# Token mixer, attention, Hyena operator and two mixture-of-experts layers

A Trainium2 kernel in Tile, and a series of changes to it. Each change is traced through the code, then its result is given.

The kernel runs a token mixer, a projection with layer norm, attention, a first expert layer over 16 experts, a Hyena operator and a second expert layer on 512 rows of width 1024. Many weights arrive by DMA in `w` staging tiles and `split` turns each into a high and a low float32r half, written by the scalar engine and by a second engine, in a `wh` tile of pool `W` or `V` or in part of a `big` tile; `mm` then sums three products per pair. Matmul results go to PSUM under the tags `ps`, `pt` and `pb`, two slots each; a `pb` tile is two banks, so the tags take 2 + 2 + 4 banks, all eight that the Trainium skill's page "PSUM — Partial Sum Buffer" gives. Semaphores come from the scheduler: a tile gets its slot at its first write and gives it back after its last reader, so loads run ahead of the matmuls as far as slots allow.

## The inputs

The reference program's inputs, by name, type and shape:

~~~text
x: float32 [1, 512, 1024]
mem: float32 [1, 256, 1024]
w_in: float32 [1, 1024, 2568]
b_i: float32 [1, 4]
b_f: float32 [1, 4]
conv_qk: float32 [1, 4, 1024]
head_norm_g: float32 [1, 512]
pool_w: float32 [1, 4, 128, 128]
pool_scale: float32 [1, 512]
w_mix_out: float32 [1, 1024, 1024]
ln_mix_g: float32 [1, 1024]
ln_mix_b: float32 [1, 1024]
w_xq: float32 [1, 1024, 1024]
w_xkv: float32 [1, 1024, 2048]
w_xo: float32 [1, 1024, 1024]
ln_x_g: float32 [1, 1024]
ln_x_b: float32 [1, 1024]
router_w: float32 [1024, 16]
router_bias: float32 [16]
w_gate: float32 [1, 16, 1024, 256]
w_up: float32 [1, 16, 1024, 256]
w_down: float32 [1, 16, 256, 1024]
ln_moe_g: float32 [1, 1024]
ln_moe_b: float32 [1, 1024]
c_2: float32 [1, 1024]
ctx_2: float32 [1, 256, 1024]
c_ctx_2: float32 [1024]
mod_w_2: float32 [1, 1024, 6144]
mod_b_2: float32 [1, 6144]
ln_g_2: float32 [1, 2, 1024]
ln_b_2: float32 [1, 2, 1024]
moe_router_2: float32 [1, 1024, 16]
moe_w1_2: float32 [1, 16, 1024, 2048]
moe_w3_2: float32 [1, 16, 1024, 2048]
moe_w2_2: float32 [1, 16, 2048, 1024]
hy_w_in_2: float32 [1, 1024, 3072]
hy_b_in_2: float32 [1, 3072]
hy_conv_w_2: float32 [1, 3, 3072]
hy_conv_b_2: float32 [1, 3072]
hy_f_w1_2: float32 [1, 33, 64]
hy_f_b1_2: float32 [1, 64]
hy_f_freq_2: float32 [1, 64]
hy_f_w2_2: float32 [1, 2, 64, 64]
hy_f_b2_2: float32 [1, 2, 64]
hy_f_w3_2: float32 [1, 64, 4096]
hy_f_bias_2: float32 [1, 2, 1024]
hy_w_out_2: float32 [1, 1024, 1024]
hy_b_out_2: float32 [1, 1024]
rw_mu_2: float32 [0, 6, 1024]
rw_wr_2: float32 [0, 1024, 1024]
rw_wk_2: float32 [0, 1024, 1024]
rw_wv_2: float32 [0, 1024, 1024]
rw_w0_2: float32 [0, 2, 1024]
rw_w1_2: float32 [0, 2, 1024, 64]
rw_w2_2: float32 [0, 2, 64, 1024]
rw_a0_2: float32 [0, 2, 1024]
rw_a1_2: float32 [0, 2, 1024, 64]
rw_a2_2: float32 [0, 2, 64, 1024]
rw_kk_2: float32 [0, 1024]
rw_ka_2: float32 [0, 1024]
rw_g1_2: float32 [0, 1024, 160]
rw_g2_2: float32 [0, 160, 1024]
rw_rk_2: float32 [0, 1024]
rw_gn_g_2: float32 [0, 1024]
rw_gn_b_2: float32 [0, 1024]
rw_wo_2: float32 [0, 1024, 1024]
fn_wo_2: float32 [0, 1024, 1024]
fn_bo_2: float32 [0, 1024]
~~~

## The kernel

This version passes the check below. Parts that the changes do not touch are left out, as marked.

~~~python
import math
from contextlib import contextmanager, nullcontext
import numpy as np
import concourse.bass as bass
import concourse.tile as tile
from concourse import mybir
F32 = mybir.dt.float32
F32R = mybir.dt.float32r
BF16 = mybir.dt.bfloat16
I32 = mybir.dt.int32
AF = mybir.ActivationFunctionType
ALU = mybir.AluOpType
AX = mybir.AxisListType
PSUM = bass.MemoryType.PSUM
DRAM = bass.MemoryType.DRAM
P = 128
S = 512
D = 1024
E = 16
NS = 64
CAP = 128
ALPHA = 2.0 ** 0.25
A1 = ()
DN = 4
TE = 13
A2 = (0,)
PERM = np.concatenate([np.arange(256), np.arange(511, 255, -1)])
def _cols(w, n=P):
    k, m = w.shape
    return w.reshape(k // P, P, m // n, n).transpose(2, 1, 0, 3)
def _rows(w, kk=2, n=512):
    k, m = w.shape
    return w.reshape(k // P // kk, kk, P, m // n, n).transpose(3, 0, 2, 1, 4).reshape(-1, P, kk, n)
def _pc(v):
    return v.reshape(-1, P).T
def _pad_cols(w, n):
    k, m = w.shape
    z = np.zeros((P, k // P, n), np.float32)
    z[:, :, :m] = w.reshape(k // P, P, m).transpose(1, 0, 2)
    return z
def _constants():
    c = {}
    c["ident"] = np.eye(P)
    c["tri"] = np.triu(np.ones((P, P)), 1)
    sg = np.zeros((P, 2, 4))
    sr = np.zeros((P, 16))
    for g in range(4):
        for h in range(4):
            sg[32 * g + h, 0, h] = 1
            sg[32 * g + 4 + h, 1, h] = 1
        for e in range(E):
            sr[32 * g + e, e] = 1
    c["sg"], c["sr"] = sg, sr
    sh = np.zeros((4, 4, P))
    for h in range(4):
        sh[h, h] = 1
    c["sh"] = sh
# ... lines 58 to 63 left out
    q = np.tile(np.arange(gw), rows).astype(np.float64)
# ... lines 65 to 108 left out
    eb[:, 2] = np.tile([4.0, 3.0, 2.0, 1.0], 4)
# ... lines 110 to 112 left out
def layout(i):
# ... lines 114 to 143 left out
    o["modb"] = g["mod_b_2"]
    o["wh"] = _cols(g["hy_w_in_2"][0])
    o["hbc"] = np.stack([_pc(g["hy_b_in_2"][0]), _pc(g["hy_conv_b_2"][0])]
                        + [_pc(g["hy_conv_w_2"][0, t]) for t in range(3)], 2)
# ... lines 148 to 162 left out
    def __init__(self, h, l):
        self.h, self.l = h, l
    def __getitem__(self, i):
        return Sp(self.h[i], self.l[i])
class Halves:
    def __init__(self, parts):
        self.parts = parts
    def __getitem__(self, i):
        return self.parts[i[1] // 4][(i[0], i[1] % 4) + tuple(i[2:])]
class Builder:
    def __init__(self, tc, T, out, dbg=None, upto=99):
        self.tc, self.nc, self.T, self.out = tc, tc.nc, T, out
        self.dbg, self.upto = dbg or {}, upto
        self.nev = 0
    def dump(self, name, ap):
        if name in self.dbg:
            self.nc.gpsimd.dma_start(self.dbg[name], ap)
    def cst(self, name, shape=None, src=None, eng=None):
        src = self.T[name] if src is None else src
        t = self.C.tile(list(src.shape) if shape is None else shape, F32, name="c_" + name, tag="c_" + name)
        (eng or self.nc.sync).dma_start(t, src)
        return t
    def mm(self, ps, a, b, first=True, last=True, skip=False):
        te = self.nc.tensor
        if isinstance(a, Sp):
            te.matmul(ps, a.h, b.h, start=first, stop=False, skip_group_check=skip)
            te.matmul(ps, a.h, b.l, start=False, stop=False, skip_group_check=skip)
            self.lastmm = te.matmul(ps, a.l, b.h, start=False, stop=last, skip_group_check=skip)
        else:
            te.matmul(ps, a, b, start=first, stop=last, skip_group_check=skip)
    def split(self, f, d, lo_eng=None, hi_eng=None):
        nc = self.nc
        if hi_eng is None:
            nc.scalar.activation(d.h, f, AF.Copy)
        else:
            hi_eng.tensor_copy(d.h, f)
        (lo_eng or nc.gpsimd).tensor_tensor(d.l, f, d.h.bitcast(F32), op=ALU.subtract)
        return d
    def evac_split(self, ps, d):
        self.evac = self.nc.scalar.activation(d.h, ps, AF.Copy)
        self.nc.vector.tensor_tensor(d.l, ps, d.h.bitcast(F32), op=ALU.subtract)
    def stage(self, src, eng=None):
        n = int(np.prod(src.shape[1:]))
        f = self.W.tile([P, 1024], F32, name="w", tag="w", bufs=self.nw)[:, :n]
        (eng or self.nc.sync).dma_start(f.rearrange("p (a b) -> p a b", b=src.shape[2]), src)
        return f
    def load_w(self, src, lo_eng=None, hi_eng=None, extra=None, eng=None, staged=None):
        f = self.stage(src, eng) if staged is None else staged
        n = f.shape[1]
        if extra is not None:
            t = extra
        else:
            self.nld += 1
            p = self.V if self.V and self.nld % 2 else self.W
            t = p.tile([P, 2, 1024], F32R, name="wh", tag="wh", bufs=3)
        r = lambda q: q[:, :n].rearrange("p (a b) -> p a b", b=src.shape[2])
        self.split(f, Sp(t[:, 0, :n], t[:, 1, :n]), lo_eng, hi_eng)
        return Sp(r(t[:, 0]), r(t[:, 1]))
    def load_f(self, src):
        return self.stage(src).rearrange("p (a b) -> p a b", b=src.shape[2])
    def psum(self, shape=None, name="ps"):
        return self.PS.tile(shape or [P, 512], F32, name=name, tag="ps", bufs=2)
    def psumt(self, name="pt"):
        return self.PS.tile([P, 512], F32, name=name, tag="pt", bufs=2)
    def psum2(self, name="pb"):
        return self.PS.tile([P, 2, 512], F32, name=name, tag="pb", bufs=2)
    def big(self, shape, dt=F32, name="A"):
        t = self.A.tile([P, 4128], dt, name=name, tag="A", bufs=self.na)
        n = int(np.prod(shape[1:]))
        v = t[:, :n]
        if len(shape) == 3:
            v = v.rearrange("p (a b) -> p a b", b=shape[2])
        elif len(shape) == 4:
            v = v.rearrange("p (a b c) -> p a b c", b=shape[2], c=shape[3])
        return v
    def bigsp(self, shape, name):
        return Sp(self.big(shape, F32R, name + "h"), self.big(shape, F32R, name + "l"))
    def wide(self, n=1024, name="wide"):
        return self.K.tile([P, 1024], F32, name=name, tag="row", bufs=self.nrow)[:, :n]
    def small(self, shape, name, dt=F32, bufs=4):
        return self.K.tile(shape, dt, name=name, tag=name, bufs=bufs)
    def work(self, n=512, dt=F32, name="wk"):
        t = self.K.tile([P, 520], dt, name=name, tag="wk", bufs=self.nwk)
        return t[:, :n]
    def rowbc(self, src_row, n=1024, eng=None):
        t = self.wide(n, "row")
        (eng or self.nc.sync).dma_start(t, src_row.to_broadcast([P, n]))
        return t
    def rsqrt(self, v, n, tag):
        y = self.small([P, n], tag + "y")
        self.lastpow = self.nc.gpsimd.tensor_tensor(y, v, self.mhalf[:, :n], op=ALU.pow)
        return y
    def ln_stats(self, r, eps):
        vec = self.nc.vector
        st = self.small([P, 2, 6], "lst")
        for h in range(2):
            vec.bn_stats(st[:, h], r[h] if isinstance(r, list) else r[:, h * 512:(h + 1) * 512])
        mv = self.small([P, 2], "lmv")
        vec.bn_aggr(mv, st.rearrange("p a b -> p (a b)"))
        ve = self.small([P, 1], "lve")
        vec.tensor_scalar(ve, mv[:, 1:2], eps, None, op0=ALU.add)
        return mv[:, 0:1], self.rsqrt(ve, 1, "l")
    def ln_stats_act(self, r, eps, junk):
        act, vec = self.nc.scalar, self.nc.vector
        s = self.small([P, 4], "lsa", bufs=2)
        act.activation(junk, r, AF.Copy, accum_out=s[:, 0:1])
        vec.tensor_scalar(s[:, 1:2], s[:, 0:1], 1.0 / D, None, op0=ALU.mult)
        vec.tensor_scalar(s[:, 2:3], s[:, 0:1], -1.0 / D, None, op0=ALU.mult)
        act.activation(junk, r, AF.Square, bias=s[:, 2:3], accum_out=s[:, 3:4])
        ve = self.small([P, 1], "lve")
        vec.tensor_scalar(ve, s[:, 3:4], 1.0 / D, eps, op0=ALU.mult, op1=ALU.add)
        return s[:, 1:2], self.rsqrt(ve, 1, "l")
    def ln_affine(self, r, eps, g, b, out=None, junk=None):
        vec = self.nc.vector
        mu, rs = self.ln_stats(r, eps) if junk is None else self.ln_stats_act(r, eps, junk)
        out = r if out is None else out
        vec.scalar_tensor_tensor(out, r, mu, g, op0=ALU.subtract, op1=ALU.mult)
        return vec.scalar_tensor_tensor(out, out, rs, b, op0=ALU.mult, op1=ALU.add)
    def ln_modulate(self, r, sc, sh, out, spread, sums=False):
        if not spread:
            return self.ln_affine(r, 1e-6, sc, sh, out=out, junk=out if sums else None)
        nc = self.nc
        mu, rs = self.ln_stats_act(r, 1e-6, out) if sums else self.ln_stats(r, 1e-6)
        nm = self.small([P, 1], "nmr")
        nc.vector.scalar_tensor_tensor(nm, mu, -1.0, rs, op0=ALU.mult, op1=ALU.mult)
        nc.scalar.activation(out, r, AF.Identity, bias=nm, scale=rs)
        nc.gpsimd.tensor_tensor(out, out, sc, op=ALU.mult)
        return nc.gpsimd.tensor_tensor(out, out, sh, op=ALU.add)
    def transpose_rows(self, src, j, d, scale=1.0):
        for h in range(2):
            ps = self.psumt()
            for k in range(4):
                c = (4 * h + k) * P
                self.turned = self.nc.tensor.transpose(ps[:, k * P:(k + 1) * P], src[:, c:c + P], self.ident)
            v = ps.rearrange("p (k t) -> p k t", t=P)
            t = slice(j * P, (j + 1) * P)
# ... lines 299 to 304 left out
    def phase(self, name):
        old = self.C
        with self.tc.tile_pool(name="ph" + name, bufs=1, side="right") as self.C:
            yield
        self.C = old
    def run(self):
        from contextlib import ExitStack
        tc, T = self.tc, self.T
        self.nw, self.nwh, self.na, self.nwk, self.nrow = 3, 6, 7, 5, 2
        with ExitStack() as st:
            self.C = st.enter_context(tc.tile_pool(name="C", bufs=1))
            self.K = st.enter_context(tc.tile_pool(name="K", bufs=2))
            self.A = st.enter_context(tc.tile_pool(name="A", bufs=1))
            self.PS = st.enter_context(tc.tile_pool(name="PS", bufs=2, space=PSUM))
            self.Z = st.enter_context(tc.tile_pool(name="Z", bufs=1))
            self.DR = st.enter_context(tc.tile_pool(name="DR", bufs=1, space=DRAM))
            self.setup()
            self.nw, self.nwf, self.V, self.nld = 3, 2, None, 0
            with ExitStack() as st:
                self.W = st.enter_context(tc.tile_pool(name="W", bufs=1))
                with self.phase("F"), tc.tile_pool(name="F", bufs=1) as self.F:
                    self.interleave((self.mixer(), 26), (self.filters(), 150))
                self.V = st.enter_context(tc.tile_pool(name="V", bufs=1))
# ... lines 328 to 355 left out
            if self.upto >= 6:
                with tc.tile_pool(name="W2", bufs=1, reuse_waits="tile") as self.W:
                    self.moe2(xr, hl, sv, af)
    def setup(self):
        nc = self.nc
        self.ident = self.cst("ident")
        self.ones = self.C.tile([P, P], F32, name="ones")
        nc.vector.memset(self.ones, 1.0)
        self.mhalf = self.C.tile([P, 4], F32, name="mhalf")
        nc.vector.memset(self.mhalf, -0.5)
        self.l1c = self.C.tile([P, 16], F32, name="l1c")
        self.hbc = self.cst("hbc")
        self.hw = self.C.tile([P, 24, 4], F32, name="hw")
    def interleave(self, *gens):
        live = [[g, 0.0, float(t)] for g, t in gens]
        while live:
            m = min(live, key=lambda q: q[1] / q[2])
            try:
                m[1] += next(m[0])
            except StopIteration:
                live.remove(m)
    def filters(self):
        nc, T = self.nc, self.T
        vec, act, pool, te = nc.vector, nc.scalar, nc.gpsimd, nc.tensor
        self.kd = self.DR.tile([2, 2, 4, P, 2, 512], F32, name="kd")
        self.kdb = self.DR.tile([2, 2, P, 512], F32, name="kdb")
# ... lines 382 to 409 left out
        ah = self.C.tile([P, 512], F32R, name="ah")
        act.activation(ah[:64], a, AF.Copy)
        vec.tensor_tensor(ah[64:], a, ah[:64].bitcast(F32), op=ALU.subtract)
        a0 = self.C.tile([64, 1], F32, name="a0")
        vec.tensor_copy(a0, a[:, 511:512])
        fkt = self.big([P, 2, 2, 1024], F32R, name="fk")
        for i in range(2):
            f = self.stage(T["fk"][:, 2 * i:2 * i + 2].rearrange("p f c k n -> p (f c) (k n)"))
            self.split(f, Sp(fkt[:, 0, i], fkt[:, 1, i]))
        v5 = lambda t: t.rearrange("p i (f c k n) -> p (i f) c k n", f=2, c=2, k=2)
        fk = Sp(v5(fkt[:, 0]), v5(fkt[:, 1]))
        kbt = self.C.tile([P, 2, 2, P], F32R, name="kb")
        kb = self.split(self.load_f(T["fkb"]), Sp(kbt[:, 0], kbt[:, 1]))
        yield 3
        fl = lambda t: t.rearrange("p a b -> p (a b)")
        for q in range(4):
            o, hf = q // 2, q % 2
            cols = slice(q * 512, (q + 1) * 512)
            bc = self.C.tile([P, 512], F32, name="bc")
            nc.sync.dma_start(bc, T["fbias"][:, cols].to_broadcast([P, 512]))
            h0 = self.C.tile([P, 512], F32, name="h0")
            for u in (1, 0):
# ... lines 432 to 440 left out
                wu = self.C.tile([P, 512], F32, name="wu", tag="fw", bufs=1)
                vec.tensor_tensor(wu, f3[:, 1], f3[:, 0], op=ALU.subtract if u else ALU.add)
                w3 = self.F.tile([P, 2, 512], F32R, name="w3", tag="w3", bufs=1)
# ... lines 444 to 460 left out
                yield 3
                if not u:
                    vec.tensor_tensor(sd[:, 0], sd[:, 0], sd[:, 1], op=ALU.max)
                    vec.tensor_tensor(sd[:, 0, 0:2], sd[:, 0, 0:2], sd[:, 0, 2:4], op=ALU.add)
# ... lines 465 to 494 left out
                if not u:
# ... lines 496 to 498 left out
                    ko = self.C.tile([P, 512], F32, name="kbo", tag="fw", bufs=1)
# ... lines 500 to 514 left out
    def ftile(self):
        return self.F.tile([P, 2, 512], F32, name="wf", tag="wf", bufs=self.nwf)
    def bigf(self, name):
        t = self.big([P, 2, 2048], F32R, name=name)
        v = lambda q: q.rearrange("p (a b c) -> p a b c", a=2, b=2)
        return Sp(v(t[:, 0]), v(t[:, 1]))
    def mixer(self):
# ... lines 522 to 543 left out
        mr = self.C.tile([4, 512], F32, name="mr")
        gc = self.C.tile([P, 4, 64], F32, name="gc")
        pv_ = {}
        def proj(src, name):
            w = self.load_w(src)
            p = self.psum(name=name)
            for k in range(8):
                self.mm(p, w[:, k], x[:, k], k == 0, k == 7)
            return p
# ... lines 553 to 577 left out
        def gates2(gn):
            p = self.psumt("pgt")
            for j in range(4):
                te.transpose(p[:, j * 64:(j + 1) * 64], gn[:, j * P:(j + 1) * P], self.ident[:64, :64])
            vec.tensor_copy(gc, p[:, :256].rearrange("p (j c) -> p j c", c=64))
        def proj_qk(u, h):
            p = proj(T["wqkvo"][4 * u + h], "pqk")
            z = self.work(520, name="z")
            vec.memset(z[:, 0:3], 0.0)
            act.activation(z[:, 3:515], p, AF.Copy)
            cw = conv[:, 4 * u + h]
            ac = self.work(name="ac")
            vec.tensor_scalar(ac, z[:, 0:512], cw[:, 0:1], None, op0=ALU.mult)
            for t in range(1, 4):
                vec.scalar_tensor_tensor(ac, z[:, t:t + 512], cw[:, t:t + 1], ac, op0=ALU.mult, op1=ALU.add)
            act.activation(qk[h % 2][u], ac, AF.Silu)
        def proj_v(h):
            p = proj(T["wqkvo"][8 + h], "pv")
            pv_[h] = self.work(name="vch")
            act.activation(pv_[h], p, AF.Copy)
        def proj_o(h):
            p = proj(T["wqkvo"][12 + h], "po")
            act.activation(sgt[h % 2], p, AF.Tanh, scale=0.5)
            vec.tensor_scalar(sgt[h % 2], sgt[h % 2], 1.0, hng[:, h:h + 1], op0=ALU.add, op1=ALU.mult)
        def head(h):
# ... lines 603 to 611 left out
            for i in range(4):
                n = S - i * P
                e = self.C.tile([P, n], F32, name=f"pp{i}", tag=f"pp{i}", bufs=1)
# ... lines 615 to 626 left out
            nv = self.C.tile([P, 4, 132], F32, name="nv", tag="nv", bufs=1)
# ... lines 628 to 660 left out
        def flip(m, p, s):
            for o, i in ((slice(0, 256), slice(0, 256)), (slice(256, 512), slice(511, 255, -1))):
                if len(s.shape) == 2 and s.shape[1] > 1:
                    vec.tensor_tensor(m[:, o], p[:, i], s[:, i], op=ALU.mult)
                else:
                    vec.tensor_scalar(m[:, o], p[:, i], s, None, op0=ALU.mult)
# ... lines 667 to 685 left out
        def pool_out(g, pw, pl):
            p = self.psumt("ppm")
            self.mm(p, pw, pl)
            flip(mixed[:, 4 + g], p, psc[:, g:g + 1])
        def heads():
            for h in range(4):
                yield from head(h)
        hs, done = heads(), 0
        gn = gates()
        last = None
        for n in range(20):
            h, c = n // 4, n % 4
            if h < 4:
                (lambda: proj_v(h), lambda: proj_qk(0, h), lambda: proj_qk(1, h), lambda: proj_o(h))[c]()
            else:
                cur = (3 - c,) + proj_u(3 - c)
                if last:
                    pool_out(*last)
                last = cur
            yield 1
            if n == 1:
                gates2(gn)
            while done < 1.5 * (n + 1) - 4:
                next(hs, None)
                done += 1
                yield 0.2
        for _ in hs:
            yield 0.5
        pool_out(*last)
        self.dump("mixed", mixed)
    def mix_out(self, xr, x1):
        m, mixed = self.bigsp([P, 8, S], "mix"), self.mixed
        for j in range(4):
            t = slice(j * P, (j + 1) * P)
            self.split(mixed[:, :, t], m[:, :, t], (self.nc.vector, self.nc.gpsimd)[j % 2])
        self.proj_ln(m, self.T["wmix"], xr, 0, x1)
    def load_rows8(self, src, lo_eng=None):
        t = self.big([P, 2, 2, 1024], F32R, name="wx")
        return [[self.load_w(src[4 * n + k], lo_eng, extra=t[:, k] if n == 0 and k < 2 else None) for k in range(4)]
                for n in range(2)]
    def proj(self, a, w, j, name):
        pb = self.psum2(name)
        for n in range(2):
            for k in range(8):
                self.mm(pb[:, n], a[:, k, j * P:(j + 1) * P], w[n][k // 2][:, k % 2], k == 0, k == 7)
        return pb.rearrange("p a b -> p (a b)")
    def proj_ln(self, a, wsrc, xr, ln, d, xs=None):
        vec = self.nc.vector
        w = self.load_rows8(wsrc)
        if ln == 0:
            self.nc.sync.dma_start(xr, self.T["xr"])
        g = self.rowbc(self.T["lnr"][2 * ln:2 * ln + 1])
        b = self.rowbc(self.T["lnr"][2 * ln + 1:2 * ln + 2])
        for j in range(4):
            pb = self.proj(a, w, j, "pb")
            vec.scalar_tensor_tensor(xr[:, j], xr[:, j], ALPHA, pb, op0=ALU.mult, op1=ALU.add)
            self.last = self.ln_affine(xr[:, j], 1e-5, g, b)
            self.transpose_rows(xr[:, j], j, d)
            if xs is not None:
                self.split(xr[:, j], xs[:, j])
    def modulation(self):
        nc, T = self.nc, self.T
        vec, te = nc.vector, nc.tensor
        c = self.small([P, 8], "mc", bufs=1)
        nc.sync.dma_start(c, T["cT"])
        nc.scalar.activation(c, c, AF.Silu)
        self.md = self.DR.tile([6, 4, 256], F32, name="md")
        for i in range(6):
            acc = self.C.tile([P, D], F32, name="macc", tag="macc", bufs=1)
            for k in range(8):
                w = self.C.tile([P, D], F32, name="wm", tag="wm", bufs=2)
                nc.sync.dma_start(w, T["modw"][i, k])
                if k == 0:
                    vec.tensor_scalar(acc, w, c[:, :1], None, op0=ALU.mult)
                else:
                    vec.scalar_tensor_tensor(acc, w, c[:, k:k + 1], acc, op0=ALU.mult, op1=ALU.add)
                if k < 7:
                    yield
            b = self.wide(name="mb")[:1]
            nc.sync.dma_start(b, T["modb"][:, i * D:(i + 1) * D])
            p = self.psumt("pmd")[:, :256]
            for w, lhs in ((acc, self.ones[:, :32]), (b, self.ones[:1, :32])):
                for g in range(4):
                    te.matmul(p[32 * g:32 * g + 32], lhs, w[:, g * 256:(g + 1) * 256], start=w is acc, stop=w is b)
            r = self.work(256, name="ms")
            nc.scalar.activation(r, p, AF.Copy, bias=1.0 if i in (1, 2, 4, 5) else 0.0)
# ... lines 772 to 774 left out
    def mdrow(self, i):
        return self.md[i].rearrange("g c -> (g c)")[None].to_broadcast([P, D])
    def modrow(self, i):
        return self.rowbc(self.mdrow(i))
    def attention(self, x):
# ... lines 780 to 783 left out
        for i in range(2):
            f = self.stage(T["memT"][:, 4 * i:4 * i + 4])
            self.split(f, Sp(mt[:, 0, i], mt[:, 1, i]))
        r8 = lambda t: t.rearrange("p a (k m) -> p (a k) m", k=4)
        mem = Sp(r8(mt[:, 0]), r8(mt[:, 1]))
        kv = self.big([P, 2, 2048], name="kv")
        kT = kv[:, 0].rearrange("p (c m) -> p c m", m=256)
        vm = kv[:, 1].rearrange("p (j c) -> p j c", j=2)
        for ck in range(4):
            p = self.psum(name="pkm").rearrange("p (i m) -> p i m", i=2)
            for i in range(2):
                w = self.load_w(T["wk"][2 * ck + i])
                for k in range(8):
                    self.mm(p[:, i], w[:, k], mem[:, k], k == 0, k == 7)
# ... lines 798 to 801 left out
        for c in range(8):
            w = self.load_w(T["wq"][c])
            p = self.psum(name="pq")
            for k in range(8):
# ... lines 806 to 811 left out
        for it in range(8):
# ... lines 813 to 838 left out
            if it % 2:
                n, b = it // 4, (it // 2) % 2
                if b == 0:
                    wv = [self.load_w(T["wvv"][4 * n + kk]) for kk in range(4)]
                pv = self.psum(name="pvm")
                for k in range(8):
# ... lines 845 to 855 left out
    def moe1(self, xr, xT, xs):
        nc, T, tc = self.nc, self.T, self.tc
        vec, act, te, pool = nc.vector, nc.scalar, nc.tensor, nc.gpsimd
        sm = lambda sh, n, dt=F32: self.C.tile([P] + sh, dt, name=n)
        rw, sr, tri = self.cst("rw"), self.cst("sr"), self.cst("tri")
        gt4, eb, i128 = self.cst("gt4"), self.cst("eb"), self.cst("i128")
        rb = self.C.tile([P, 16], F32, name="rb")
# ... lines 863 to 867 left out
        self.yd = yd = self.DR.tile([E * CAP + 1, D], F32, name="yd")
# ... lines 869 to 901 left out
        vec.tensor_reduce(gx, gs, axis=AX.X, op=ALU.max)
        b4 = lambda a: a[:, :, None].to_broadcast([P, 4, 4])
        tt(gk, gs, b4(gx), op=ALU.is_equal)
        tt(gk, gk, eb[:, 2, :].rearrange("p (j g) -> p j g", g=4), op=ALU.mult)
# ... lines 906 to 943 left out
        def rows_of(pr):
            oh = ohs[:, pr % 2].rearrange("p (j u c) -> p j u c", j=4, u=2)
            eq = tt(oh, i128[:, None, None, :].to_broadcast([P, 4, 2, CAP]),
                    sv[:, :, 2 * pr:2 * pr + 2, None].to_broadcast([P, 4, 2, CAP]), op=ALU.is_equal)
            return oh, self.big([P, 8, 2, 2 * CAP], F32R, name="xe"), pr, eq
        def gates(cur):
# ... lines 950 to 953 left out
            gr = self.C.tile([32, 256], F32, name="gr")
# ... lines 955 to 985 left out
        def up(e, pair):
            xe = pair[1][:, :, :, (e % 2) * CAP:(e % 2 + 1) * CAP]
            w = []
            for i in range(4):
                with tc.issue_after(after[4 * e + i > 2].ins) if e < 2 else nullcontext():
                    w.append(self.load_w(T["wgu"][e, i], lo_eng=vec))
            p = self.psum(name="pgu")
            for k in range(8):
# ... lines 994 to 998 left out
        def turn(e, hb):
            pt = self.psum(name="pht2")
            for k in range(2):
                te.transpose(pt[:, k * P:(k + 1) * P], hb[:, k * P:(k + 1) * P], self.ident)
            ht = hts[:, e % 2].rearrange("p (a k s) -> p a k s", a=2, k=2)
            ht = Sp(ht[:, 0], ht[:, 1])
            self.evac_split(pt[:, :256].rearrange("p (k s) -> p k s", k=2), ht)
            return ht
        def down(e, ht, gate):
            t = self.big([P, 2, 2, 1024], F32R, name="wx") if e > 1 else [None] * 4
            w = [self.load_w(T["wd"][e, i], lo_eng=vec, extra=t[:, i] if e > 1 else None) for i in range(2)]
            pb = self.psum2("pye")
            for n in range(2):
                for k in range(2):
                    self.mm(pb[:, n], ht[:, k], w[k][:, 0, n * 512:(n + 1) * 512], k == 0, k == 1)
            o = self.wide(name="ye")
            act.activation(o, pb.rearrange("p a b -> p (a b)"), AF.Copy, scale=gate)
            nc.scalar.dma_start(yd[e * CAP:(e + 1) * CAP], o)
            return o
        def where():
            tr = sm([2, 4, E], "tr")
            vec.tensor_scalar(tr[:, 1], sv, float(CAP), None, op0=ALU.is_le)
            e16 = lambda r: eb[:, r][:, None].to_broadcast([P, 4, E])
            vec.scalar_tensor_tensor(tr[:, 0], sv, -1.0, e16(0), op0=ALU.add, op1=ALU.add)
            tt(tr[:, 0], tr[:, 0], tr[:, 1], op=ALU.mult)
            tt(over, wt, tr[:, 1], op=ALU.mult)
            tt(over, wt, over, op=ALU.subtract)
            sb = sm([2, 4, E], "sb")
            tt(sb[:, 0], mk, e16(1), op=ALU.mult)
            vec.tensor_reduce(gx, sb[:, 0], axis=AX.X, op=ALU.max)
            tt(sb[:, 1], sb[:, 0], gx[:, :, None].to_broadcast([P, 4, E]), op=ALU.is_equal)
            tt(sb[:, 0], mk, sb[:, 1], op=ALU.subtract)
            pk = sm([2, 4], "pk")
            for u in range(2):
                tt(sb[:, u], tr[:, 0], sb[:, u], op=ALU.mult)
            vec.tensor_reduce(pk, sb, axis=AX.X, op=ALU.add)
            vec.tensor_scalar(ig, pk, float(E * CAP), None, op0=ALU.add)
        hb = nxt = None
        after = self.last, ready
        for e in range(E + 1):
            u = e % 2
            if nxt and u == 0 and e < E:
                cur, gt, nxt = nxt, gn, None
            if e < E:
                h2 = up(e, cur)
            if e == 0:
                where()
                ov = self.big([P, 3584], name="ov")
                vec.memset(ov[:, :1], 0.0)
                pq = self.psum2("pq")
                vec.memset(pq[:, 0, :1], 0.0)
                with tc.If(nc.values_load(cint[0:1, 0:1], min_val=0, max_val=S) > CAP):
                    self.overflow(xr, xT, over, ov, pq)
            if u == 0 and e + 2 < E:
                nxt = rows_of(e // 2 + 1)
                gn = gates(nxt)
            if hb is not None:
                ht = turn(e - 1, hb)
            if nxt:
                gather(nxt, 4 * u)
            if hb is not None:
                o = down(e - 1, ht, gate)
            hb, gate = h2, gt[u]
            if e == TE:
                t = self.big([P, 5 * 512], name="table")
                place, table, three = t[:73, :512].rearrange("p (j t) -> p j t", j=4), t[:73, 512:1536], t[:65, 1536:]
                nc.gpsimd.dma_start(place, T["place"])
                nc.gpsimd.dma_start(table[:72], T["table"])
                nc.gpsimd.dma_start(table[72:73], T["lnr"][5:6])
                for i, src in enumerate((T["lnr"][4:5], self.mdrow(1)[:1], self.mdrow(0)[:1])):
                    nc.gpsimd.dma_start(three[32 * i:32 * i + 1], src)
                tables = place, table, three
        self.early = [self.load_w(T["wh"][c], vec) for c in range(2)]
        return ig, tables
    def overflow(self, xr, xT, over, ov, pq):
        nc, T = self.nc, self.T
        vec, act, te = nc.vector, nc.scalar, nc.tensor
        w = ov[:, :1024].rearrange("p (k n) -> p k n", k=2)
        wd = ov[:, 1024:3072].rearrange("p (k n) -> p k n", k=2)
        hb, ht = ov[:, 3072:3328], ov[:, 3328:3584]
        for e in range(E):
            nc.sync.dma_start(wd, T["wd"][e].rearrange("k p a n -> p (k a) n"))
            for jj in (0, 2):
                for i in range(4):
                    nc.sync.dma_start(w, T["wgu"][e, i])
                    for j in (jj, jj + 1):
                        for k in range(2):
                            self.mm(pq[:, j % 2], xT[:, 2 * i + k, j * P:(j + 1) * P], w[:, k],
                                    i + k == 0, i + k == 4)
                for j in (jj, jj + 1):
                    p = pq[:, j % 2]
                    act.activation(hb, p[:, :256], AF.Silu)
                    vec.tensor_tensor(hb, hb, p[:, 256:], op=ALU.mult)
                    vec.tensor_scalar(hb, hb, over[:, j, e:e + 1], None, op0=ALU.mult)
                    for k in range(2):
                        te.transpose(p[:, k * P:(k + 1) * P], hb[:, k * P:(k + 1) * P], self.ident)
                    act.activation(ht, p[:, :256], AF.Copy)
                    for n in range(2):
                        c = slice(n * 512, (n + 1) * 512)
                        for k in range(2):
                            self.mm(p, ht[:, k * P:(k + 1) * P], wd[:, k, c], k == 0, k == 1)
                        vec.tensor_tensor(xr[:, j, c], xr[:, j, c], p, op=ALU.add)
    def combine(self, xr, ig, tables):
        nc, T = self.nc, self.T
# ... lines 1103 to 1105 left out
        pe = self.big([P, 4, D], name="pe")
        one = lambda i: (self.ones[32 * i:32 * i + 1], three[32 * i:32 * i + 1], rows[:, i])
        where = lambda j: (place[:, j], table, pe[:, j])
        done = []
        def spread(a, b, o):
            p = self.psum2("prw")
            for n in range(2):
                nc.tensor.matmul(p[:, n], a, b[:, n * 512:(n + 1) * 512])
            done.append(act.activation(o, p.rearrange("p a b -> p (a b)"), AF.Copy))
# ... lines 1115 to 1128 left out
        def norms(j):
            vec.tensor_tensor(xr[:, j], xr[:, j], ys[:, j], op=ALU.add)
            last.append(self.ln_affine(xr[:, j], 1e-5, g, pe[:, j]))
            mo = self.wide(name="mo")
            last.append(self.ln_modulate(xr[:, j], sc, sh, mo, False))
            return mo
# ... lines 1135 to 1152 left out
    def hyena_first(self, hl, loads):
        q = [self.psum(name="phy") for _ in range(2)]
        for _ in range(2):
            t = self.psum2("phy2")
            q += [t[:, 0], t[:, 1]]
        ws, ins = self.early, [i.ins for i in (self.evac, self.lastpow)]
        fs = []
        with self.tc.issue_after(loads.ins):
            fs = [self.stage(self.T["wh"][c], self.nc.scalar) for c in range(2, 5)]
        with self.tc.issue_after(ins[0]), self.tc.issue_after(ins[1]):
            ws += [self.load_w(self.T["wh"][c], eng=self.nc.scalar, staged=f)
                   for c, f in zip(range(2, 6), fs + [None])]
        for w, p in zip(ws, q):
# ... lines 1166 to 1168 left out
    def hyena(self, hl, first):
# ... lines 1170 to 1177 left out
        def rows_v(c, f):
            pt = self.psumt("pef")
            for b in range(4):
                te.transpose(pt[:, b * P:(b + 1) * P], f[:, b * P:(b + 1) * P], self.ident)
            s = slice((c % 4) * P, (c % 4 + 1) * P)
            q = eo[c // 4]
            self.evac_split(pt.rearrange("p (b c) -> p b c", b=4), Sp(q[:, 0, :, s], q[:, 1, :, s]))
        def rows_x1(c, o):
            pt = self.psumt("px1")
            for b in range(4):
                te.transpose(pt[:, b * P:(b + 1) * P], o[:, b * P:(b + 1) * P], self.ident)
            act.activation(x1T[:, :, (c - 8) * P:(c - 7) * P], pt.rearrange("p (b c) -> p b c", b=4), AF.Copy)
        def ring(pool=None):
            return (pool or self.W).tile([P, 2, 1024], F32R, name="wh", tag="wh", bufs=3)
        def const(n, f, t, a):
            v = self.split(self.stage(T[n][:, f]), Sp(t[:, 0], t[:, 1]), vec)
            r = lambda q: q.rearrange("p (b c) -> p b c", b=a)
            return Sp(r(v.h), r(v.l))
        for c in range(24):
# ... lines 1197 to 1200 left out
            else:
                if c == 20:
                    df = [const("df", f, ring(self.V), 2)
                          for f in range(2)]
                w = self.load_w(T["wh"][c], extra=ring() if c >= 20 else None)
                p = self.psum(name="phy")
                for k in range(8):
# ... lines 1208 to 1224 left out
            if c < 8:
# ... lines 1226 to 1229 left out
                tt(f[:, 256:], o[:, :256], o[:, 256:], op=ALU.subtract)
                late = lambda c=c, f=f: rows_v(c, f)
            elif c < 16:
                late = lambda c=c, o=o: rows_x1(c, o)
        t = self.big([P, 2, 2, 1024], F32R, name="di")
        di = [const("di", f, t[:, f], 4) for f in range(2)]
        src = {}
        acc = {}
        z2 = []
        wo = []
        def forward(o, hf, ft):
# ... lines 1241 to 1247 left out
            for f in range(2):
                p = (self.psum, self.psumt)[ft % 2](name=f"px{f}")
                for k in range(2):
                    self.mm(p, df[f][:, k, ft * P:(ft + 1) * P], src[o, hf][:, 2 * f + k], k == 0, k == 1)
                xs.append(p)
            t = [self.C.tile([P, 512], F32, name=f"sp{i}", tag="sp", bufs=6) for i in range(4)]
            pt = ring().rearrange("p i (a c) -> p i a c", a=2)
            for i, (a, b, op) in enumerate(((kr, ki, ALU.add), (ki, kb, ALU.subtract))):
                tt(t[2 * i], xs[i], (kr, kb)[i], op=ALU.mult)
# ... lines 1257 to 1260 left out
        def low(r):
            for i in range(2):
                tt(r[2][:, i, 1], r[i], r[2][:, i, 0].bitcast(F32), op=ALU.subtract)
            return [Sp(r[2][:, i, 0], r[2][:, i, 1]) for i in range(2)]
        def inverse(o, hf, ft, pr):
# ... lines 1266 to 1272 left out
            else:
                for c in range(4):
                    for f in range(2):
                        self.mm(a[c // 2][:, c % 2, f * 256:(f + 1) * 256], pr[f][:, c * P:(c + 1) * P],
                                di[f][:, ft], ft == 0 and f == 0, ft == 3 and f == 1, skip=True)
        def middle(hf):
            a, s = acc[0, hf], slice(hf * 512, hf * 512 + 512)
# ... lines 1280 to 1283 left out
            q = self.big([P, 2, 4, 512], F32R, name="e2")
            src[1, hf] = d = Sp(q[:, 0], q[:, 1])
            def half(b):
                p, m = slice(b, None, 2), x1T[:, b::2, s]
                tt(e[:, b], h[:, b], h[:, 2 + b], op=ALU.add)
                pool.tensor_tensor(e[:, 2 + b], h[:, b], h[:, 2 + b], op=ALU.subtract)
                tt(e[:, p], e[:, p], m, op=ALU.mult)
                pool.tensor_tensor(h[:, b], e[:, b], e[:, 2 + b], op=ALU.add)
                tt(h[:, 2 + b], e[:, b], e[:, 2 + b], op=ALU.subtract)
                self.split(h[:, p], Sp(d.h[:, p], d.l[:, p]), vec)
# ... lines 1294 to 1316 left out
        for hf in range(2):
            src[0, hf] = Sp(eo[hf][:, 0], eo[hf][:, 1])
        steps = [(o, hf, ft) for o in range(2) for hf in range(2) for ft in range(4)]
        raw, prs = {}, {}
        for n in range(len(steps) + 2):
            if n in (10, 12, 14):
                if not wo:
                    t = self.big([P, 2, 2, 1024], F32R, name="wx")
                    t = [t[:, 0], t[:, 1], ring(self.V)]
                wo.append(self.load_w(T["who"][len(wo)], vec, extra=t[len(wo)]))
            if n < len(steps):
                raw[n] = forward(*steps[n])
            if 1 <= n <= len(steps):
                prs[n - 1] = low(raw.pop(n - 1))
            if n >= 2:
                o, hf, ft = steps[n - 2]
                inverse(o, hf, ft, prs.pop(n - 2))
                if ft == 3:
                    (middle, final)[o](hf)
        wo += [self.load_w(T["who"][i], vec, extra=ring((self.V, self.W)[i % 2])) for i in range(3, 8)]
        return Halves(z2), [wo[:4], wo[4:]]
    def route2(self, xr, z2, w):
# ... lines 1339 to 1351 left out
        aff = self.Z.tile([P, 4, E], F32, name="aff")
        sv = self.Z.tile([P, 4, E], F32, name="sv")
        at = self.C.tile([E, 3, S], F32, name="at")
# ... lines 1355 to 1358 left out
        def product(j, k0):
            if k0 == 0:
                if j < 2:
                    pbs[j] = [(self.psum, self.psumt)[j](name="pho") for _ in range(2)]
                else:
                    t = self.psum2("pho")
                    pbs[j] = [t[:, 0], t[:, 1]]
            for n in range(2):
                for k in range(k0, k0 + 4):
                    self.mm(pbs[j][n], z2[:, k, j * P:(j + 1) * P], w[n][k // 2][:, k % 2], k == 0, k == 7)
        def norms(j):
            for n in range(2):
                c = slice(n * 512, (n + 1) * 512)
                tt(hl[:, j, c], pbs[j][n], g2[:, c], op=ALU.mult)
                tt(xr[:, j, c], xr[:, j, c], hl[:, j, c], op=ALU.add)
            self.ln_affine(xr[:, j], 1e-5, g, b, junk=hl[:, j] if j in A1 else None)
            self.ln_modulate(xr[:, j], sc, sh, hl[:, j], j < 1, j in A2)
# ... lines 1376 to 1394 left out
        def columns(j):
            pt = self.psumt("pat")[:E, :P]
            te.transpose(pt, aff[:, j], self.ident)
            if j < 2:
                act.activation(at[:, 0, j * P:(j + 1) * P], pt, AF.Copy)
            else:
                n = 768 - j * P
                vec.tensor_copy(at[:, 0, n - P:n], pt[:, ::-1])
# ... lines 1403 to 1416 left out
        m8 = self.C.tile([E, 8], F32, name="m8")
# ... lines 1418 to 1430 left out
    def moe2(self, xr, hl, sv, aff):
# ... lines 1432 to 1434 left out
        i64 = self.W.tile([P, NS], F32, name="i64", tag="i64")
        nc.sync.dma_start(i64, T["i128"][:, :NS])
        m5 = self.W.tile([P, 512], F32, name="m5", tag="m5")
# ... lines 1438 to 1440 left out
        def last_rows():
            for i in range(2):
                p = self.psum2("prw")
                for n in range(2):
                    r = self.W.tile([P, 512], F32, name="rw", tag="xe", bufs=2)[:1]
                    nc.sync.dma_start(r, T["lnr"][8 + i:9 + i, n * 512:(n + 1) * 512])
                    te.matmul(p[:, n], self.ones[:1], r)
                act.activation(gb[i].rearrange("p (a b) -> p a b", a=2), p, AF.Copy)
        ring = [self.big([P, 2, 2048], name="ra") for _ in range(5)]
        ring += [self.W.tile([P, 2, 2048], F32, name="r", tag="r", bufs=2) for _ in range(2)]
        ring = [t[:, i] for t in ring for i in range(2)]
        ring += [self.W.tile([P, 2048], F32, name="r1", tag="r1")]
        at = [0]
        def piece(src):
            t = ring[at[0] % len(ring)].rearrange("p (a b) -> p a b", b=src.shape[2])
            at[0] += 1
            nc.sync.dma_start(t, src)
            return t
        def gather(e):
            oh = self.W.tile([P, 4, NS], F32, name="oh", tag="oh", bufs=2)
# ... lines 1461 to 1472 left out
            xe = self.W.tile([P, 2, 4, NS], F32, name="xe", tag="xe", bufs=2)
# ... lines 1474 to 1476 left out
        for e in range(E):
            ht = self.W.tile([P, 8, P], F32, name="ht", tag="ht", bufs=2)
# ... lines 1479 to 1501 left out
            ct = self.W.tile([P, 512], F32, name="ct", tag="ct", bufs=2)
# ... lines 1503 to 1515 left out
            yt = self.W.tile([P, 512], F32, name="yt", tag="yt", bufs=2)
# ... lines 1517 to 1525 left out
            for j in range(4):
                pb = pbs[j]
                if e == E - 1 and j == 3:
                    for n in range(2):
                        te.matmul(pb[n], self.ident, xr[:, 3, n * 512:(n + 1) * 512], start=True, stop=False)
                if pb is None:
                    t = self.psum2("pcb")
                    pb = [t[:, n] for n in range(2)]
# ... lines 1534 to 1546 left out
def kernel(**inputs):
# ... lines 1548 to 1551 left out
    T = {n[3:]: nc.dram_tensor(n, a.shape, F32, kind="ExternalInput").ap() for n, a in arrays.items()}
    out = nc.dram_tensor("out_0", (P, 4, D), F32, kind="ExternalOutput").ap()
# ... lines 1554 to 1561 left out
~~~

## The check

Each version is built for the chip and then run in the instruction-level simulator with its race detector on. The run must end, and the outputs must be finite and agree with the reference within bounds. A version can fail by a data race (a PSUM bank conflict among them), a semaphore race, a deadlock, NaN or inf, wrong values, a read of memory that it has not written, or a refusal by the build. The simulator fills memory that was never written with NaN and refuses most reads of bytes that still belong to an earlier tile. Tile gives a tile its slot at its first write; tiles of one tag take their slots in the order in which the code first writes them, while other ready work may be reordered; a deadlock over slots is found when the kernel is built.

## Change 1, to the kernel above

~~~diff
--- before.py
+++ after.py
@@ -23,6 +23,7 @@
 A1 = ()
 DN = 4
 TE = 13
+EA = 3
 A2 = (0,)
 PERM = np.concatenate([np.arange(256), np.arange(511, 255, -1)])
 def _cols(w, n=P):
@@ -203,7 +204,11 @@
         self.nc.vector.tensor_tensor(d.l, ps, d.h.bitcast(F32), op=ALU.subtract)
     def stage(self, src, eng=None):
         n = int(np.prod(src.shape[1:]))
-        f = self.W.tile([P, 1024], F32, name="w", tag="w", bufs=self.nw)[:, :n]
+        self.ns = getattr(self, "ns", 0) + 1
+        if getattr(self, "xst", None) is not None and self.ns % 4 == 0:
+            f = self.xst.tile([P, 1024], F32, name="w", tag="wS", bufs=1)[:, :n]
+        else:
+            f = self.W.tile([P, 1024], F32, name="w", tag="w", bufs=self.nw)[:, :n]
         (eng or self.nc.sync).dma_start(f.rearrange("p (a b) -> p a b", b=src.shape[2]), src)
         return f
     def load_w(self, src, lo_eng=None, hi_eng=None, extra=None, eng=None, staged=None):
@@ -719,10 +724,12 @@
             t = slice(j * P, (j + 1) * P)
             self.split(mixed[:, :, t], m[:, :, t], (self.nc.vector, self.nc.gpsimd)[j % 2])
         self.proj_ln(m, self.T["wmix"], xr, 0, x1)
-    def load_rows8(self, src, lo_eng=None):
+    def load_rows8(self, src, lo_eng=None, early=0):
+        ring = lambda: self.W.tile([P, 2, 1024], F32R, name="wh", tag="wh", bufs=3)
+        w = [self.load_w(src[i], lo_eng, extra=ring()) for i in range(early)]
         t = self.big([P, 2, 2, 1024], F32R, name="wx")
-        return [[self.load_w(src[4 * n + k], lo_eng, extra=t[:, k] if n == 0 and k < 2 else None) for k in range(4)]
-                for n in range(2)]
+        w += [self.load_w(src[i], lo_eng, extra=t[:, i - early] if i < early + 2 else None) for i in range(early, 8)]
+        return [w[:4], w[4:]]
     def proj(self, a, w, j, name):
         pb = self.psum2(name)
         for n in range(2):
@@ -731,7 +738,7 @@
         return pb.rearrange("p a b -> p (a b)")
     def proj_ln(self, a, wsrc, xr, ln, d, xs=None):
         vec = self.nc.vector
-        w = self.load_rows8(wsrc)
+        w = self.load_rows8(wsrc, vec, 0 if ln else EA)
         if ln == 0:
             self.nc.sync.dma_start(xr, self.T["xr"])
         g = self.rowbc(self.T["lnr"][2 * ln:2 * ln + 1])
@@ -1033,6 +1040,7 @@
                 tt(sb[:, u], tr[:, 0], sb[:, u], op=ALU.mult)
             vec.tensor_reduce(pk, sb, axis=AX.X, op=ALU.add)
             vec.tensor_scalar(ig, pk, float(E * CAP), None, op0=ALU.add)
+        self.xst = self.C
         hb = nxt = None
         after = self.last, ready
         for e in range(E + 1):
@@ -1068,6 +1076,7 @@
                 for i, src in enumerate((T["lnr"][4:5], self.mdrow(1)[:1], self.mdrow(0)[:1])):
                     nc.gpsimd.dma_start(three[32 * i:32 * i + 1], src)
                 tables = place, table, three
+        self.xst = None
         self.early = [self.load_w(T["wh"][c], vec) for c in range(2)]
         return ig, tables
     def overflow(self, xr, xT, over, ov, pq):
~~~

The change loads the first three weights of `proj_ln`'s first `load_rows8` into `W`'s `wh` before taking `wx`, moves their low halves to the vector engine, and stages every fourth expert load of `moe1` in a one-slot `wS`. Two things are to be checked: whether the eight live weights fit the three `wh` slots each of `W` and `V`, and whether each `wS` tile is released before its successor's DMA.

`proj` reads `w[n][k // 2]` for both `n` at each of four `j`, so all eight weights live until the matmuls of `j = 3`. `ring()` puts weights 0, 1 and 2 in `W`, and `wx` holds 3 and 4. Weights 5, 6 and 7 get `extra=None`, so `load_w` picks the pool by `self.nld % 2`; of three consecutive counts at least one is even and picks `W`. That is a fourth `wh` tile for three slots.

Its `activation` waits for the release of one of weights 0 to 2, which needs the matmuls of `j = 3`. The two `pb` slots go to `j = 0` and `j = 1`, so `j = 2` waits until the `scalar_tensor_tensor` of `j = 0` has read its `pb`. That read waits for the `n = 1` matmuls of `j = 0`, which need the unwritten weight. The circle is closed.

A `wS` tile is read only by the two instructions of `split` in its own `load_w`, coded before the next `stage`. Its single slot adds no wait to this circle.

Verdict: it deadlocks.

Result: the version deadlocked.

~~~text
DeadlockException: Deadlock detected!
Tile wh_2033 (needed by I-2034, InstActivation from kernel.py::197) is waiting for a slot of tag 'wh' (without tag= or offset=, a tile's tag is its name) of pool 'W' (bufs=3); all of that tag's slots are held by wh_2002, wh_2007, wh_2012.
Tile pb_2196 (needed by I-2197, InstMatmult from kernel.py::189) is waiting for a slot of tag 'pb' (without tag= or offset=, a tile's tag is its name) of pool 'PS' (bufs=2); all of that tag's slots are held by pb_2046, pb_2121.
Tile w_2360 (needed by I-2361, InstDMACopy from kernel.py::212) is waiting for a slot of tag 'w' (without tag= or offset=, a tile's tag is its name) of pool 'W' (bufs=3); all of that tag's slots are held by w_2031, w_2350, w_2354.
[cut]
~~~

## Change 2, to the kernel above

~~~diff
--- before.py
+++ after.py
@@ -23,6 +23,7 @@
 A1 = ()
 DN = 4
 TE = 13
+EA = 2
 A2 = (0,)
 PERM = np.concatenate([np.arange(256), np.arange(511, 255, -1)])
 def _cols(w, n=P):
@@ -203,7 +204,11 @@
         self.nc.vector.tensor_tensor(d.l, ps, d.h.bitcast(F32), op=ALU.subtract)
     def stage(self, src, eng=None):
         n = int(np.prod(src.shape[1:]))
-        f = self.W.tile([P, 1024], F32, name="w", tag="w", bufs=self.nw)[:, :n]
+        self.ns = getattr(self, "ns", 0) + 1
+        if getattr(self, "xst", None) is not None and self.ns % 4 == 0:
+            f = self.xst.tile([P, 1024], F32, name="w", tag="wS", bufs=1)[:, :n]
+        else:
+            f = self.W.tile([P, 1024], F32, name="w", tag="w", bufs=self.nw)[:, :n]
         (eng or self.nc.sync).dma_start(f.rearrange("p (a b) -> p a b", b=src.shape[2]), src)
         return f
     def load_w(self, src, lo_eng=None, hi_eng=None, extra=None, eng=None, staged=None):
@@ -719,10 +724,12 @@
             t = slice(j * P, (j + 1) * P)
             self.split(mixed[:, :, t], m[:, :, t], (self.nc.vector, self.nc.gpsimd)[j % 2])
         self.proj_ln(m, self.T["wmix"], xr, 0, x1)
-    def load_rows8(self, src, lo_eng=None):
+    def load_rows8(self, src, lo_eng=None, early=0):
+        ring = lambda: self.W.tile([P, 2, 1024], F32R, name="wh", tag="wh", bufs=3)
+        w = [self.load_w(src[i], lo_eng, extra=ring()) for i in range(early)]
         t = self.big([P, 2, 2, 1024], F32R, name="wx")
-        return [[self.load_w(src[4 * n + k], lo_eng, extra=t[:, k] if n == 0 and k < 2 else None) for k in range(4)]
-                for n in range(2)]
+        w += [self.load_w(src[i], lo_eng, extra=t[:, i - early] if i < early + 2 else None) for i in range(early, 8)]
+        return [w[:4], w[4:]]
     def proj(self, a, w, j, name):
         pb = self.psum2(name)
         for n in range(2):
@@ -731,7 +738,7 @@
         return pb.rearrange("p a b -> p (a b)")
     def proj_ln(self, a, wsrc, xr, ln, d, xs=None):
         vec = self.nc.vector
-        w = self.load_rows8(wsrc)
+        w = self.load_rows8(wsrc, vec, 0 if ln else EA)
         if ln == 0:
             self.nc.sync.dma_start(xr, self.T["xr"])
         g = self.rowbc(self.T["lnr"][2 * ln:2 * ln + 1])
@@ -1033,6 +1040,7 @@
                 tt(sb[:, u], tr[:, 0], sb[:, u], op=ALU.mult)
             vec.tensor_reduce(pk, sb, axis=AX.X, op=ALU.add)
             vec.tensor_scalar(ig, pk, float(E * CAP), None, op0=ALU.add)
+        self.xst = self.C
         hb = nxt = None
         after = self.last, ready
         for e in range(E + 1):
@@ -1068,6 +1076,7 @@
                 for i, src in enumerate((T["lnr"][4:5], self.mdrow(1)[:1], self.mdrow(0)[:1])):
                     nc.gpsimd.dma_start(three[32 * i:32 * i + 1], src)
                 tables = place, table, three
+        self.xst = None
         self.early = [self.load_w(T["wh"][c], vec) for c in range(2)]
         return ig, tables
     def overflow(self, xr, xT, over, ov, pq):
~~~

The change loads two weights of `proj_ln`'s first `load_rows8` into `W`'s `wh` ahead of `wx`, puts low halves on the vector engine, and stages every fourth expert load of `moe1` in `wS`. Two things are to be checked: whether the one `wS` slot is free at each reuse, and whether the two early tiles plus `load_w`'s alternating ones need at most three `wh` slots per pool.

`stage` writes a `wS` tile with one DMA, and `split` in the same `load_w` reads it twice, in the `activation` for `d.h` and the subtraction for `d.l`. Both reads are coded before the next `stage` call. A later DMA into the slot therefore waits on reads coded before it, and one slot suffices.

`ring()` places weights 0 and 1 in `W`, and `wx` holds 2 and 3. Weights 4 to 7 take four consecutive counts of `self.nld`: two odd ones go to `V`, two even ones to `W`. `V` uses two slots of three, but `W` needs 2 + 2 = 4. The second even count, weight 6 or 7, finds no slot.

The three tiles that hold `W` are read up to `j = 3`. Both `pb` slots belong to `j = 0` and `j = 1`; `j = 2` needs the first one back, after the `scalar_tensor_tensor` of `j = 0`. That instruction waits for `n = 1` matmuls reading the very weight that has no slot. None of these can advance.

Verdict: it deadlocks.

Result: the version deadlocked.

~~~text
DeadlockException: Deadlock detected!
Tile pb_2196 (needed by I-2197, InstMatmult from kernel.py::189) is waiting for a slot of tag 'pb' (without tag= or offset=, a tile's tag is its name) of pool 'PS' (bufs=2); all of that tag's slots are held by pb_2046, pb_2121.
Tile wh_2038 (needed by I-2039, InstActivation from kernel.py::197) is waiting for a slot of tag 'wh' (without tag= or offset=, a tile's tag is its name) of pool 'W' (bufs=3); all of that tag's slots are held by wh_2002, wh_2007, wh_2028.
Tile w_2360 (needed by I-2361, InstDMACopy from kernel.py::212) is waiting for a slot of tag 'w' (without tag= or offset=, a tile's tag is its name) of pool 'W' (bufs=3); all of that tag's slots are held by w_2036, w_2350, w_2354.
[cut]
~~~

## Change 3, to the kernel above

~~~diff
--- before.py
+++ after.py
@@ -23,6 +23,7 @@
 A1 = ()
 DN = 4
 TE = 13
+EA = 3
 A2 = (0,)
 PERM = np.concatenate([np.arange(256), np.arange(511, 255, -1)])
 def _cols(w, n=P):
@@ -203,7 +204,11 @@
         self.nc.vector.tensor_tensor(d.l, ps, d.h.bitcast(F32), op=ALU.subtract)
     def stage(self, src, eng=None):
         n = int(np.prod(src.shape[1:]))
-        f = self.W.tile([P, 1024], F32, name="w", tag="w", bufs=self.nw)[:, :n]
+        self.ns = getattr(self, "ns", 0) + 1
+        if getattr(self, "xst", None) is not None and self.ns % 4 == 0:
+            f = self.xst.tile([P, 1024], F32, name="w", tag="wS", bufs=1)[:, :n]
+        else:
+            f = self.W.tile([P, 1024], F32, name="w", tag="w", bufs=self.nw)[:, :n]
         (eng or self.nc.sync).dma_start(f.rearrange("p (a b) -> p a b", b=src.shape[2]), src)
         return f
     def load_w(self, src, lo_eng=None, hi_eng=None, extra=None, eng=None, staged=None):
@@ -719,10 +724,15 @@
             t = slice(j * P, (j + 1) * P)
             self.split(mixed[:, :, t], m[:, :, t], (self.nc.vector, self.nc.gpsimd)[j % 2])
         self.proj_ln(m, self.T["wmix"], xr, 0, x1)
-    def load_rows8(self, src, lo_eng=None):
+    def load_rows8(self, src, lo_eng=None, early=0):
+        ring = lambda p: p.tile([P, 2, 1024], F32R, name="wh", tag="wh", bufs=3)
+        w = [self.load_w(src[i], None, extra=ring(self.W)) for i in range(early)]
         t = self.big([P, 2, 2, 1024], F32R, name="wx")
-        return [[self.load_w(src[4 * n + k], lo_eng, extra=t[:, k] if n == 0 and k < 2 else None) for k in range(4)]
-                for n in range(2)]
+        w += [self.load_w(src[i], lo_eng, extra=t[:, i - early]) for i in range(early, early + 2)]
+        w += [self.load_w(src[i], lo_eng, extra=ring((self.V, self.W)[i % 2 and not early])) for i in range(early + 2, 8)]
+        if early:
+            self.nld = 1
+        return [w[:4], w[4:]]
     def proj(self, a, w, j, name):
         pb = self.psum2(name)
         for n in range(2):
@@ -731,7 +741,7 @@
         return pb.rearrange("p a b -> p (a b)")
     def proj_ln(self, a, wsrc, xr, ln, d, xs=None):
         vec = self.nc.vector
-        w = self.load_rows8(wsrc)
+        w = self.load_rows8(wsrc, vec, 0 if ln else EA)
         if ln == 0:
             self.nc.sync.dma_start(xr, self.T["xr"])
         g = self.rowbc(self.T["lnr"][2 * ln:2 * ln + 1])
@@ -1033,6 +1043,7 @@
                 tt(sb[:, u], tr[:, 0], sb[:, u], op=ALU.mult)
             vec.tensor_reduce(pk, sb, axis=AX.X, op=ALU.add)
             vec.tensor_scalar(ig, pk, float(E * CAP), None, op0=ALU.add)
+        self.xst = self.C
         hb = nxt = None
         after = self.last, ready
         for e in range(E + 1):
@@ -1068,6 +1079,7 @@
                 for i, src in enumerate((T["lnr"][4:5], self.mdrow(1)[:1], self.mdrow(0)[:1])):
                     nc.gpsimd.dma_start(three[32 * i:32 * i + 1], src)
                 tables = place, table, three
+        self.xst = None
         self.early = [self.load_w(T["wh"][c], vec) for c in range(2)]
         return ig, tables
     def overflow(self, xr, xT, over, ov, pq):
~~~

The change names the pool of every `load_rows8` weight, loads three of the first call's weights ahead of `wx`, sets `self.nld` to 1 there, and stages every fourth expert load of `moe1` in `wS`. Two things are to be checked: whether each call holds at most three `wh` tiles in `W` and in `V`, and whether the later alternation from `self.nld` finds free `wh` slots.

With `early` at 3, weights 0, 1 and 2 go to `ring(self.W)` and 3 and 4 to `wx`. For `i` of 5, 6 and 7, `i % 2 and not early` is 0 or `False`, which indexes `self.V`. The call holds three tiles in `W` and three in `V`. With `early` at 0, `wx` takes 0 and 1, even `i` (2, 4, 6) goes to `V` and odd `i` (3, 5, 7) to `W`. Each call needs exactly three slots per pool.

Every weight of `load_rows8` passes `extra`, so the calls leave the count alone except for `self.nld = 1`; the next free load counts 2 and takes `W`, the one after takes `V`. The four `wvv` weights and the four of `up` split two and two whatever the parity, and the two of `down` for `e` of 0 and 1 split one and one. `ws` adds two from `self.early` and four from `hyena_first`, three per pool. Their slots come back after matmuls coded earlier, so none of these waits points forward. A `wS` tile is read by the two instructions of `split` in its own `load_w`, coded before the next `stage`, so its one slot suffices.

Verdict: it passes the check.

Result: the version passed the check.

## Change 4, on top of change 3

~~~diff
--- before.py
+++ after.py
@@ -23,7 +23,6 @@
 A1 = ()
 DN = 4
 TE = 13
-EA = 3
 A2 = (0,)
 PERM = np.concatenate([np.arange(256), np.arange(511, 255, -1)])
 def _cols(w, n=P):
@@ -725,13 +724,10 @@
             self.split(mixed[:, :, t], m[:, :, t], (self.nc.vector, self.nc.gpsimd)[j % 2])
         self.proj_ln(m, self.T["wmix"], xr, 0, x1)
     def load_rows8(self, src, lo_eng=None, early=0):
-        ring = lambda p: p.tile([P, 2, 1024], F32R, name="wh", tag="wh", bufs=3)
-        w = [self.load_w(src[i], None, extra=ring(self.W)) for i in range(early)]
+        ring = lambda: self.W.tile([P, 2, 1024], F32R, name="wh", tag="wh", bufs=3)
+        w = [self.load_w(src[i], lo_eng, extra=ring()) for i in range(early)]
         t = self.big([P, 2, 2, 1024], F32R, name="wx")
-        w += [self.load_w(src[i], lo_eng, extra=t[:, i - early]) for i in range(early, early + 2)]
-        w += [self.load_w(src[i], lo_eng, extra=ring((self.V, self.W)[i % 2 and not early])) for i in range(early + 2, 8)]
-        if early:
-            self.nld = 1
+        w += [self.load_w(src[i], lo_eng, extra=t[:, i - early] if i < early + 2 else None) for i in range(early, 8)]
         return [w[:4], w[4:]]
     def proj(self, a, w, j, name):
         pb = self.psum2(name)
@@ -741,7 +737,7 @@
         return pb.rearrange("p a b -> p (a b)")
     def proj_ln(self, a, wsrc, xr, ln, d, xs=None):
         vec = self.nc.vector
-        w = self.load_rows8(wsrc, vec, 0 if ln else EA)
+        w = self.load_rows8(wsrc)
         if ln == 0:
             self.nc.sync.dma_start(xr, self.T["xr"])
         g = self.rowbc(self.T["lnr"][2 * ln:2 * ln + 1])
@@ -1043,7 +1039,6 @@
                 tt(sb[:, u], tr[:, 0], sb[:, u], op=ALU.mult)
             vec.tensor_reduce(pk, sb, axis=AX.X, op=ALU.add)
             vec.tensor_scalar(ig, pk, float(E * CAP), None, op0=ALU.add)
-        self.xst = self.C
         hb = nxt = None
         after = self.last, ready
         for e in range(E + 1):
~~~

The change removes `EA`, calls `load_rows8` with its defaults, returns the later weights to `load_w`'s alternation between `V` and `W`, and no longer sets `self.xst` to `self.C`. Two things are to be checked: whether the six weights outside `wx` split three and three over the `wh` slots, and whether `stage` with `self.xst` unset or `None` always takes a `w` tile from `W`.

`load_rows8(wsrc)` runs with `early` at 0, so the first list is empty and `ring` is never called. `wx` takes weights 0 and 1 as `t[:, 0]` and `t[:, 1]`. Weights 2 to 7 pass `extra=None`, and `load_w` raises `self.nld` once for each. Six consecutive counts hold three odd and three even values, so three tiles go to `V` and three to `W`, whatever the count was before. With `bufs=3` in each pool all eight weights can stay live through the four `j` of `proj_ln`, and no write waits for a release that depends on it.

The printed assignment to `self.xst` that remains is `self.xst = None`, after the expert loop. Before it `getattr(self, "xst", None)` returns its default `None`, and after it the stored `None`. The first half of the test is false both times, so the value of `self.ns % 4` does not matter and `stage` takes a `w` tile from `W` with `self.nw` slots. Each that `load_w` stages is released after the two reads of `split`.

Verdict: it passes the check.

Result: the version passed the check.

## Change 5, on top of change 3

~~~diff
--- before.py
+++ after.py
@@ -204,11 +204,7 @@
         self.nc.vector.tensor_tensor(d.l, ps, d.h.bitcast(F32), op=ALU.subtract)
     def stage(self, src, eng=None):
         n = int(np.prod(src.shape[1:]))
-        self.ns = getattr(self, "ns", 0) + 1
-        if getattr(self, "xst", None) is not None and self.ns % 4 == 0:
-            f = self.xst.tile([P, 1024], F32, name="w", tag="wS", bufs=1)[:, :n]
-        else:
-            f = self.W.tile([P, 1024], F32, name="w", tag="w", bufs=self.nw)[:, :n]
+        f = self.W.tile([P, 1024], F32, name="w", tag="w", bufs=self.nw)[:, :n]
         (eng or self.nc.sync).dma_start(f.rearrange("p (a b) -> p a b", b=src.shape[2]), src)
         return f
     def load_w(self, src, lo_eng=None, hi_eng=None, extra=None, eng=None, staged=None):
~~~

The change makes `stage` take every tile from `W`'s `w` tag again, so `wS` and the counter go, while `load_rows8` keeps its three early weights and `self.xst` is still assigned. Two things are to be checked: whether the `w` ring of `self.nw` slots serves every `moe1` load without a circular wait, and whether each `load_rows8` call needs at most three `wh` slots in `W` and in `V`.

`run` sets `self.nw` to 3. In `moe1`, `up` stages four weights per expert and `down` two. A `w` tile is written by its DMA and read by the two instructions of `split` in the same `load_w`, so the fourth load waits on the `split` of an earlier load. That `split` needs room for its result: the weights of `up` take two `wh` tiles in `V` and two in `W`, those of `down` one each, or parts of a `wx` for `e > 1`. A `wh` slot comes back after matmuls coded before. The `issue_after` edges lead to `self.last` and `ready`, both taken in `after` ahead of the loop. Each of these waits points backward, and three slots suffice.

The first `load_rows8` call puts weights 0 to 2 in `W`, 3 and 4 in `wx`, and 5 to 7 in `V`, since `not early` is `False`. The second puts 0 and 1 in `wx`, 2, 4 and 6 in `V`, and 3, 5 and 7 in `W`. Each pool serves three tiles from three slots.

Verdict: it passes the check.

Result: the version passed the check.

## Change 6, on top of change 3

~~~diff
--- before.py
+++ after.py
@@ -23,7 +23,7 @@
 A1 = ()
 DN = 4
 TE = 13
-EA = 3
+EA = 2
 A2 = (0,)
 PERM = np.concatenate([np.arange(256), np.arange(511, 255, -1)])
 def _cols(w, n=P):
~~~

The change lowers `EA` from 3 to 2, so the first `load_rows8` call puts two weights in `W`'s `wh` before `wx` and the last four after it through `ring((self.V, self.W)[i % 2 and not early])`. Two things are to be checked: whether the weights that expression sends to `V` fit its three `wh` slots while all eight are live, and whether `self.nld = 1` leaves later loads a free slot.

With `early` at 2, weights 0 and 1 go to `W`, 2 and 3 to `wx`, and `i` runs from 4 to 7 in the last list. `not early` is `False`, so `i % 2 and not early` is 0 or `False` at all four, and the index is always `self.V`. Weights 4, 5 and 6 fill the three `wh` slots of `V`; weight 7 needs a fourth, while `W` uses two of three.

Weight 7 is `w[1][3]`, read at `n = 1`, `k = 6` and `7` of every `j`. Its `activation` waits for 4, 5 or 6 to be released, which needs the matmuls of `j = 3`. `j = 0` and `j = 1` hold both `pb` slots, and `j = 2` gets one after the `scalar_tensor_tensor` of `j = 0`. That waits for the matmuls on weight 7, so the circle closes.

`self.nld = 1` sends the next free load to `W` and the one after to `V`. It moves none of these eight weights, all of which pass `extra`, and leaves the circle untouched.

Verdict: it deadlocks.

Result: the version deadlocked.

~~~text
DeadlockException: Deadlock detected!
Tile pb_2196 (needed by I-2197, InstMatmult from kernel.py::189) is waiting for a slot of tag 'pb' (without tag= or offset=, a tile's tag is its name) of pool 'PS' (bufs=2); all of that tag's slots are held by pb_2046, pb_2121.
Tile wh_2036 (needed by I-2039, InstActivation from kernel.py::197) is waiting for a slot of tag 'wh' (without tag= or offset=, a tile's tag is its name) of pool 'V' (bufs=3); all of that tag's slots are held by wh_2021, wh_2026, wh_2031.
Tile w_2360 (needed by I-2361, InstDMACopy from kernel.py::212) is waiting for a slot of tag 'w' (without tag= or offset=, a tile's tag is its name) of pool 'W' (bufs=3); all of that tag's slots are held by w_2037, w_2350, w_2354.
[cut]
~~~
